# A change to a kernel

A Trainium2 kernel in raw Bass. Each change is traced through the code before it is run; then its result is given, and at the end why.

## The inputs

From the reference program:

~~~python
D_MODEL = 2048
BATCH = 1
SEQ = 256
DEPTH = 1
DEC_BATCH = 8
DEC_SEQ = 1
PAST_LEN = 1024
PAGE_SIZE = 128
EPS = 1e-6
NEG_INF = -1e30
F32 = jnp.float32
POOL_WINDOWS = (2, 4, 8, 16)
POOL_GROUP = D_MODEL // 8
POOL_WIDTH = POOL_GROUP * len(POOL_WINDOWS)
POOL_HIST = max(POOL_WINDOWS) - 1
DIL_CONFIGS = ((128, 1), (512, 4), (2048, 16))
N_DIL = len(DIL_CONFIGS)
DIL_HEAD_DIM = 128
DIL_HEADS = D_MODEL // 256
DIL_WIDTH = DIL_HEADS * DIL_HEAD_DIM
DIL_BLOCK = 128
GLA_HEADS = 4
GLA_KEY_WIDTH = D_MODEL // 2
GLA_VAL_WIDTH = D_MODEL
GLA_DK = GLA_KEY_WIDTH // GLA_HEADS
GLA_DV = GLA_VAL_WIDTH // GLA_HEADS
GLA_RANK = 16
GLA_TAU = 16.0
GLA_CHUNK = 64
N_BRANCH = 3
COL_SIZES = (POOL_WIDTH,) + (DIL_WIDTH,) * (3 * N_DIL) + (GLA_KEY_WIDTH, GLA_KEY_WIDTH, GLA_VAL_WIDTH, GLA_VAL_WIDTH, GLA_RANK, N_BRANCH * D_MODEL)
N_IN = sum(COL_SIZES)
REL_BUCKETS = 32
REL_MAX_DIST = 2048
N_REL_HEADS = N_DIL * DIL_HEADS
MEM_LEN = 256
X_HEADS = 4
D_FF = 11 * D_MODEL // 4
~~~

The reference program's inputs, by name, type and shape:

~~~text
x_prompt: float32 [1, 256, 2048]
x_sample: float32 [8, 1, 2048]
state_pool: float32 [1, 8, 15, 1024]
cache_dil1_kv: float32 [1, 8, 128, 2, 8, 128]
cache_dil2_kv: float32 [1, 8, 512, 2, 8, 128]
cache_dil3_kv: float32 [1, 8, 1024, 2, 8, 128]
state_gla: float32 [1, 8, 4, 256, 512]
cache_mem_kv: float32 [1, 8, 256, 2, 4, 256]
state_ffn_conv: float32 [1, 8, 2, 11264]
mem_prompt: float32 [1, 256, 2048]
rel_bias: float32 [32, 24]
norm_mix_pre: float32 [1, 2048]
norm_mix_post: float32 [1, 2048]
w_in: float32 [1, 2048, 22544]
pool_w: float32 [1, 4, 256, 256]
pool_scale: float32 [1, 1024]
gla_w_a2: float32 [1, 16, 1024]
gla_b_a: float32 [1, 1024]
gla_norm: float32 [1, 2048]
w_br_pool: float32 [1, 1024, 2048]
w_br_dil: float32 [1, 1024, 2048]
w_br_gla: float32 [1, 2048, 2048]
w_mix_out: float32 [1, 2048, 2048]
norm_x_pre: float32 [1, 2048]
norm_x_post: float32 [1, 2048]
norm_mem: float32 [1, 2048]
w_xq: float32 [1, 2048, 1024]
w_xkv: float32 [1, 2048, 2048]
w_xo: float32 [1, 1024, 2048]
norm_ffn_pre: float32 [1, 2048]
norm_ffn_post: float32 [1, 2048]
w_up: float32 [1, 2048, 11264]
conv_w: float32 [1, 3, 11264]
conv_b: float32 [1, 11264]
w_down: float32 [1, 5632, 2048]
~~~

## The kernel

This version passes the check below. Parts that the changes do not touch are left out, as marked.

~~~python
from contextlib import ExitStack
import numpy as np
import concourse.bass as bass
from concourse import mybir
from concourse.alu_op_type import AluOpType as ALU
F32 = mybir.dt.float32
F32R = mybir.dt.float32r
ACT = mybir.ActivationFunctionType
AX = mybir.AxisListType
ds = bass.ds
P = 128
D = 2048
NP = 256
NS = 8
T = NP + NS
# ... lines 16 to 29 left out
DSLOTS = (128, 128, 64)
CACHE = (128, 512, 1024)
SSEEN = sum(DSLOTS)
H = 8
E = 128
# ... lines 35 to 38 left out
PC_MIXPRE, PC_MIXPOST, PC_XPRE, PC_XPOST, PC_MEM, PC_FPRE, PC_FPOST = range(0, 112, 16)
PC_PSCALE, PC_BA, PC_GNORM, PC_CW, PC_CB = 112, 120, 128, 144, 408
# ... lines 41 to 51 left out
    def at(self, name, body=0):
        return self.sem, body * self.n + (self.n + self.names.index(name) + 1)
class Phase:
    def __init__(self, book, slots, outs, bodies):
        self.c0, self.slots, self.outs = book["c"], slots, outs
# ... lines 57 to 60 left out
        self.evac = book["evac"]
# ... lines 62 to 73 left out
    def before(self, b, i=0):
        return self.evac[b], i * self.outs.count(b) + (self.base[b] + 1)
def build(nc, A):
    with ExitStack() as ctx:
# ... lines 78 to 85 left out
        def at(name, shape, off, dt=F32):
            return nc.alloc_sbuf_tensor_at(name, shape, dtype=dt, offset=off, align_bytes=8)
        TB = T * 4
        W_RAW, W_HI, W_LO = (region(RING * SLOT * 4) for _ in range(3))
        R_HH, R_HL = (region(KB * TB) for _ in range(2))
        R_YH, R_YL = (region(FH * TB) for _ in range(2))
        R_M = region(KB * TB)
        R_X = region(KB * TB)
        R_CONST = region(512 * 2 + 2048)
        R_Z = region(21984)
# ... lines 96 to 105 left out
        ident = at("identity", [P, P], R_CONST)
# ... lines 107 to 109 left out
        onehot = at("onehot", [33, 3 * 383 + SSEEN + 3], R_Z + 2560)
# ... lines 111 to 149 left out
        vcache = at("v_cache", [P, 3, NS, E], R_X)
        s1 = at("scores_late", [P, 3, NP], R_X + 12288)
        s0 = at("scores_early", [P, 3, P], R_X + 15360)
        yt3, yt4 = R_YH + 8 * TB, R_YL + 8 * TB
        kcache = at("k_cache", [P, NS, E], yt3)
# ... lines 155 to 176 stand in the diff
        UW, UP, US = 400, 15, 272
        u_ctx = at("pool_context", [P, 4, UW], R_X)
        wsum = [at(f"pool_window_sums{n}", [P, 2, UW], R_X + 6400 + 3200 * n) for n in range(2)]
# ... lines 180 to 222 left out
            return (sqr, cg, cv)[t % 9 // 3][:, t % 3, :]
        bank = [ctx.enter_context(nc.psum_tensor(f"bank{b}", [P, 512], F32)) for b in range(8)]
        d_toep = nc.dram_tensor("scratch_bias", [3, 8, 384], F32, kind="Internal").ap()
# ... lines 226 to 232 stand in the diff
        slot_loaded = [sem(f"slot{r}_loaded") for r in range(RING)]
        hi_ready = sem("weights_hi_ready")
        lo_ready = sem("weights_lo_ready")
        projected = sem("slots_projected")
        evac = [sem(f"bank{b}_emptied") for b in range(3)]
        book = {"c": 0, "bank": {0: 0, 1: 0, 2: 0}, "evac": evac}
# ... lines 239 to 250 left out
        for kind, n in DB_SLOTS:
# ... lines 252 to 276 left out
        def steps(name, names):
            counted.append(Steps(sem(name), names))
            return counted[-1]
        A_SET = steps("scalar_setup", "sq0 sq2 root sx0 sx2 " + " ".join(f"hi{t}" for t in range(KB)))
        V_SET = steps("vector_setup", "sq1 var rstd sx1 par tz0 tz1 tz2 sb " + " ".join(f"lo{t}" for t in range(KB)) + " sel")
        P_SET = steps("tensor_setup", "par tz0 tz1 tz2 sb " + " ".join(f"x{t}" for t in range(KB)))
        G_SET = steps("gpsimd_setup", "ident0 ident ones neg stat keep1 keep apart rows0")
        A_PRE = steps("scalar_gate", "abs0 exp0 ln0 abs1 exp1 ln1 ea")
        DEC = [slice(0, 2), slice(2, 8)]
        V_PRE = steps("vector_gate", " ".join(f"z{t}" for t in range(8)) + " " + " ".join(
            f"min{n} scale{n} " + " ".join(f"scan{t}" for t in range(d.start, d.stop)) for n, d in enumerate(DEC)))
# ... lines 288 to 295 left out
        A_GT = steps("scalar_gla_tail", " ".join(f"sd{b}_{t}" for b in range(NS) for t in range(2))
                     + " om0 om1 om2 om3 os sq root yh0 yh1 yh2 yh3")
        V_GT = steps("vector_gla_tail", "qm " + " ".join(f"sn{b}_{t}" for b in range(NS) for t in range(2))
                     + " var rstd on osr yl0 yl1 yl2 yl3")
        P_GT = steps("tensor_gla_tail", " ".join(f"os{b}" for b in range(NS)) + " ot ssq")
        A_DIL = steps("scalar_dil", "kv0 kv1 e1 e0")
        V_DIL = steps("vector_dil", "b1_0 b0_0 qk0 b1_1 b0_1 m0 sc0 b1_2 b0_2 qk1 mx1 mx0 rc n1 n0")
# ... lines 303 to 309 stand in the diff
        V_DB = steps("vector_dil_branch", " ".join(f"add{n}" for n in range(KB)))
        A_PO = steps("scalar_pool", "h0 d0 h1 d1 h2 d2 h3 d3 " + " ".join(f"y{t}" for t in range(8)))
# ... lines 312 to 320 left out
        A_MH = steps("scalar_merged", "m0 m1 m2 m3")
        V_MH = steps("vector_merged", "m0 m1 m2 m3 zero")
# ... lines 323 to 368 left out
        A_X = steps("scalar_x", x_names({"qs": "qt", "sm": "se", "ps": "ps", "po": "om0 om1 om2 om3", "pv": "xo",
# ... lines 370 to 400 left out
        dq_st = sem("dil_q_stored")
        bs_in = sem("bias_sample_loaded")
        k_in = sem("k_cache_loaded")
        k2_in = sem("k_cache_third_group_loaded")
        v_in = sem("v_cache_loaded")
        qb_in = sem("q_spread_loaded")
        kv_st = [sem(f"kv{g}_stored") for g in range(3)]
        qs_st = [sem(f"qkv_sample{g}_stored") for g in range(3)]
# ... lines 409 to 438 left out
        def load(sp, p, j, i, parts):
            sp.wait_ge(lo_ready, p.c(j, i) * 2 + 2)
            r = p.s(j)
            for b0, nb, width, src in parts:
                sp.dma_start(raw[:, r, b0 * P:b0 * P + nb * width].rearrange("p (k n) -> p k n", n=width),
                             src.rearrange("(k p) n -> p k n", p=P)).then_inc(slot_loaded[r], 16)
# ... lines 445 to 468 left out
        def turn(out, in_, rows):
            return nc.tensor.transpose(out, in_, ident[0:rows, 0:rows])
# ... lines 471 to 475 left out
        def wait_loop(pool, *waits):
            for s, value in waits:
                pool.wait_ge(s, value)
            pool.sem_inc(gpsimd_turns, 1)
        def wait_here(sp, *waits):
            for s, value in waits:
# ... lines 482 to 487 stand in the diff
        mem_cache = A["cache_mem_kv"][0].rearrange("b (m p) v h e -> v h p b m e", p=P)
        block = ctx.enter_context(nc.Block())
        @block.sync
        def _(sp):
# ... lines 492 to 511 left out
                return [(0, 8, 2 * P, w[:, ds(i * 2 * P, 2 * P)])]
            def k_load(h, g):
                wait_here(sp, V_DT.at("sc2", h - 1) if g == 0 else V_DIL.at("sc0", h))
# ... lines 515 to 524 stand in the diff
            def dil_loads(h, first):
                for j in range(9):
                    if not first:
                        if j == 2:
                            k_load(h - 1, 1)
                        if j == 3:
                            v_load(h - 1)
                    if j == 5:
                        if first:
                            sp.wait_ge(bt_made, 48)
                            sp.wait_ge(projected, PH_DIL.c(0))
                        bias_load(h)
                    load(sp, PH_DIL, j, h, w_cols(h * E + (COL_DIL + 3 * DIL_W * (j // 3) + DIL_W * (j % 3))))
# ... lines 538 to 552 left out
                    load(sp, p_e, q, 0, pair_src(w, 6 + q))
            def dil_last(j):
                if j == 1:
                    k_load(7, 1)
                if j == 2:
                    v_load(7)
            for j in range(DR):
                load(sp, PH_DIL_G, j, 0, gate_src(1, j))
                dil_last(j)
            for j, (kind, n) in enumerate(DB_SLOTS):
                load(sp, PH_DIL_B, j, 0, pair_src(A["w_br_dil"][0], n) if kind == "pair" else gate_src(1, n))
            sp.wait_ge(*G_DT.at("st2", 7))
            sp.wait_ge(*P_DT.at("pvs", 7))
# ... lines 566 to 628 left out
        def _(pool):
# ... lines 630 to 641 left out
            pool.wait_ge(*G_SET.at("keep1"))
            nc.gpsimd.memset(scan_keep[:, 0:NP:64], 0.0).then_inc(G_SET("keep"), 1)
            nc.gpsimd.memset(g_qm[:, :, :, :], 0.0).then_inc(G_SET("apart"), 1)
            nc.gpsimd.memset(g_om[:, :], 0.0).then_inc(G_SET("rows0"), 1)
            pool.wait_ge(*V_SET.at("tz2"))
            pool.dma_start(d_toep[:, :, 0:383].rearrange("g h d -> h g d"), toep[:, :, 0:383]).then_inc(bias_stored, 16)
            pool.wait_ge(*V_SET.at("sb"))
            pool.dma_start(d_sbias[:, 0:SSEEN + 3], sbias_all[:, 0:SSEEN + 3]).then_inc(bias_stored, 16)
# ... lines 650 to 679 left out
            def v_spread(h, q):
# ... lines 681 to 683 left out
                else:
                    wait_loop(pool, V_GT.at(f"sn{2 * q - 3}_1", h))
                rows = d_vs[ds(h, 1), 2 * q:2 * q + 2, :].rearrange("a b v -> a (b v)")
                pool.dma_start(g_vb[:, 2 * r:2 * r + 2, :].rearrange("p b v -> p (b v)"),
                               rows.to_broadcast([P, 1024])).then_inc(vb_in[r], 16)
            def gla_tail(h):
                for q in range(4):
                    wait_loop(pool, V_GT.at(f"sn{2 * q + 1}_1", h))
# ... lines 692 to 702 left out
            for q in range(3):
                pool.wait_ge(ss_out[q], state_count(3 if q == 0 else q, 3))
            pool.wait_ge(S_stored, 4 * 16)
# ... lines 706 to 717 stand in the diff
                    if g or m:
# ... lines 719 to 726 stand in the diff
            def dil_body(h):
                dil_group(h, 0, G_DIL("st0"))
# ... lines 729 to 735 stand in the diff
            with pool.Fori(1, 8) as h:
                dil_tail(h - 1)
                dil_body(h)
            dil_tail(7)
            pool.wait_ge(*P_DT.at("pvs", 7))
# ... lines 741 to 753 left out
            def key_rows(n):
                pool.wait_ge(*V_KV.at(f"t{4 * n + 3}"))
                cols = slice(n * 512, n * 512 + 512)
# ... lines 757 to 793 left out
        def _(act):
# ... lines 795 to 797 left out
            for name, r0 in groups:
                src = A[name].rearrange("l (t p) -> (l t) p", p=P)
# ... lines 800 to 828 left out
            for t in range(KB):
                act.wait_ge(*P_SET.at(f"x{t}"))
                nc.scalar.activation(h_hi[:, t, :], bank[3 + t % 5][:, 0:T], ACT.Copy,
                                     scale=param(PC_MIXPRE, t)).then_inc(A_SET(f"hi{t}"), 1)
# ... lines 833 to 907 left out
            def gla_tail(k, h):
                if k < 5:
                    for b in TAIL_SEQS[k]:
                        act.wait_ge(ss_in[b // 2 % 3], state_count(b // 2, h))
                        for t in range(2):
                            st = pair_state(b)[:, t, :]
                            nc.scalar.activation(st, st, ACT.Copy, scale=la[:, ds(h * 2 + t, 1), NP + b])\
                                .then_inc(A_GT(f"sd{b}_{t}"), 1)
                if k == 5:
                    act.wait_ge(*P_GT.at("os7", h))
                    for c in range(4):
                        rows = slice(32 * c, 32 * c + NS)
# ... lines 920 to 930 left out
                if k == 8:
# ... lines 932 to 934 left out
                    for v in range(4):
                        nc.scalar.activation(y_hi[:, ds(h * 4 + v, 1), :], g_o[:, v:v + 1, :], ACT.Copy,
                                             scale=param(PC_GNORM, h * 4 + v)).then_inc(A_GT(f"yh{v}"), 1)
# ... lines 938 to 940 left out
            for j in range(GR):
# ... lines 942 to 945 left out
                nc.scalar.activation(gates[j][:, 0, :], bank[p.outs[j]][:, 0:T], ACT.Sigmoid).then_inc(evac[p.outs[j]], 1)
# ... lines 947 to 949 left out
            for j, (kind, n) in enumerate(GB_SLOTS):
                act.wait_ge(projected, p.c(j) + 1)
                if kind == "gate":
                    act.wait_ge(*p.saved(GB_SLOTS.index(("branch", n - GR))))
                    nc.scalar.activation(gates[n - GR][:, 0, :], bank[p.outs[j]][:, 0:T], ACT.Sigmoid)\
                        .then_inc(evac[p.outs[j]], 1)
                split_hi(act, p, j)
            def copy(out, in_):
                return nc.scalar.activation(out, in_, ACT.Copy)
            def dil_body(h, tail, first=False):
                p = PH_DIL
                for j in range(9):
                    g = j // 3
                    act.wait_ge(projected, p.c(j, h) + 1)
# ... lines 964 to 970 stand in the diff
                        g = (3, 8).index(j)
                        act.wait_ge(*P_DIL.at(f"kv{g}", h))
                        act.wait_ge(*G_DIL.at(f"st{g}", h - 1))
                        act.wait_ge(*P_DT.at("pv", h - 1))
                        copy(kvtok[:, g, :, :, :].rearrange("p v m e -> p (v m e)"), bank[6][:, :])\
                            .then_inc(A_DIL(f"kv{g}"), 1)
                    if j == 8:
                        for n, (sc, st, mx) in enumerate(((s1, 0, "mx1"), (s0, 1, "mx0"))):
                            act.wait_ge(*V_DIL.at(mx, h))
                            flat = sc[:, :, :].rearrange("p g k -> p (g k)")
                            nc.scalar.activation(flat, flat, ACT.Exp, bias=dst[:, st:st + 1],
                                                 accum_out=dst[:, 2 + st:3 + st]).then_inc(A_DIL(("e1", "e0")[n]), 1)
            def dil_tail(k, h):
                if k == 0:
                    act.wait_ge(*P_DT.at("kv2", h))
                    act.wait_ge(*G_DT.at("st2", h - 1))
                    copy(kvtok[:, 2, :, :, :].rearrange("p v m e -> p (v m e)"), bank[6][:, :])\
                        .then_inc(A_DT("kv2"), 1)
                if k == 1:
                    for g in (0, 2):
                        act.wait_ge(*P_DT.at(f"pt{g}", h))
                        copy(pT[:, g, :], bank[3 + g][:, 0:384]).then_inc(A_DT(f"pt{g}"), 1)
                if k == 2:
                    act.wait_ge(*P_DT.at("pv", h))
                    copy(y_hi[:, ds(h, 1), 0:NP], bank[7][:, None, 0:NP]).then_inc(A_DT("yh"), 1)
# ... lines 996 to 1001 stand in the diff
                                         accum_out=dss[:, 1:2]).then_inc(A_DT("se"), 1)
                if k == 6:
# ... lines 1004 to 1010 stand in the diff
                        rows = slice(32 * c, 32 * c + NS)
                        copy(dom[rows, :], bank[3][rows, 0:E]).then_inc(A_DT(f"om{c}"), 1)
                if k == 8:
                    act.wait_ge(*P_DT.at("pvs", h))
                    copy(y_hi[:, ds(h, 1), NP:T], bank[3][:, None, E:E + NS]).then_inc(A_DT("yhs"), 1)
# ... lines 1016 to 1019 left out
            def pair_gates(p_g, p_b, p_e, ring, tail, early=None):
                for j in range(4):
                    act.wait_ge(projected, p_g.c(j) + 1)
                    nc.scalar.activation(ring[:, j, :], bank[p_g.outs[j]][:, 0:T], ACT.Sigmoid)\
                        .then_inc(evac[p_g.outs[j]], 1)
# ... lines 1025 to 1028 left out
                with act.Fori(0, 3) as i:
                    for j in range(6):
                        act.wait_ge(projected, p_b.c(j, i) + 1)
                        if j % 3:
# ... lines 1033 to 1035 left out
                            nc.scalar.activation(ring[:, 2 * q + r, :], bank[p_b.outs[k]][:, 0:T], ACT.Sigmoid)\
                                .then_inc(evac[p_b.outs[k]], 1)
# ... lines 1038 to 1043 left out
            def dil_gate(p, j, k, n):
                act.wait_ge(projected, p.c(j) + 1)
                if n == 4:
                    act.wait_ge(*P_DT.at("qs2", 7))
                if n >= DR:
                    act.wait_ge(*p.saved(DB_OUT["pair", (n - DR) // 2, (n - DR) % 2]))
                nc.scalar.activation(gates_d[n % DR][:, :], bank[p.outs[k]][:, 0:T], ACT.Sigmoid).then_inc(evac[p.outs[k]], 1)
# ... lines 1051 to 1058 left out
            for j in range(8):
# ... lines 1060 to 1068 left out
                copy(u[:, US + 15:US + 16 * NS:16], ps[:, NP:T]).then_inc(evac[PH_PU.outs[j]], 1)
# ... lines 1070 to 1077 left out
            def pool_scaled(k):
                if k != 4:
                    return
                for t in range(8):
# ... lines 1082 to 1085 left out
                    nc.scalar.activation(y_hi[:, t, :], bank[PH_PW.outs[t]][:, 0:T], ACT.Copy,
                                         scale=param(PC_PSCALE, t)).then_inc(A_PO(f"y{t}"), 1)
# ... lines 1088 to 1171 left out
            def x_piece(w, h):
# ... lines 1173 to 1190 left out
                if w == "sm":
# ... lines 1192 to 1194 left out
                    nc.scalar.activation(ssx[:, :], bank[7][0:NS, 0:NP], ACT.Exp, scale=1.0 / 16, bias=xss[:, 1:2],
                                         accum_out=xss[:, 2:3]).then_inc(A_X(f"se_{h}"), 1)
# ... lines 1197 to 1317 left out
        def _(pe):
# ... lines 1319 to 1359 left out
            def gla_head(h, tail):
                p = PH_GLA
                for j in range(12):
# ... lines 1363 to 1399 left out
                    def inter(name):
                        for v in range(4):
                            for t in range(2):
                                mm = nc.tensor.matmul(bank[5][:, v * P:v * P + P], g_S[:, t, v * P:v * P + P],
                                                      g_qt[:, t, P:NP], start=False, stop=v == 3 and t == 1,
                                                      skip_group_check=True)
# ... lines 1406 to 1422 left out
            def gla_tail(k, h):
                if 1 <= k < 6:
                    for b in TAIL_SEQS[k - 1]:
                        pe.wait_ge(*V_GT.at(f"sn{b}_1", h))
# ... lines 1427 to 1460 left out
            def y_ready(n):
                return V_GT.at("yl3", 2) if n < 12 else V_GT.at(f"yl{n - 12}", 3)
# ... lines 1463 to 1465 left out
            def dil_scores(h, g):
                p = PH_DIL
                pe.wait_ge(*p.saved(3 * g + 1, h))
                if g == 0:
                    pe.wait_ge(*A_DT.at("pt2", h - 1))
                    pe.wait_ge(*V_DT.at("pt1", h - 1))
                else:
                    pe.wait_ge(*V_DIL.at(f"b0_{g - 1}", h))
                q, k = qkvT[:, 3 * g, :], qkvT[:, 3 * g + 1, :]
# ... lines 1475 to 1478 left out
            def dil_turn(h, g, st):
                pe.wait_ge(*PH_DIL.saved(3 * g + 2, h))
                pe.wait_ge(*(A_DT.at("kv2", h - 1) if g == 0 else A_DIL.at(f"kv{g - 1}", h)))
                for v in range(2):
                    for m in range(2):
                        mm = turn(bank[6][:, (2 * v + m) * P:(2 * v + m + 1) * P],
# ... lines 1485 to 1493 stand in the diff
                    if j == 5:
                        pe.wait_ge(*V_DIL.at("qk0", h))
# ... lines 1496 to 1500 left out
            def dil_tail(k, h, last=False):
                if k == 0:
                    dil_turn(h, 2, P_DT)
                if k == 1:
                    pe.wait_ge(*V_DIL.at("n0", h))
                    pe.wait_ge(*V_DT.at("yls", h - 1))
                    for g in range(3):
                        for n, src in enumerate((s0[:, g, :], s1[:, g, 0:P], s1[:, g, P:NP])):
                            mm = turn(bank[3 + g][:, n * P:n * P + P], src, P)
                        mm.then_inc(P_DT(f"pt{g}"), 1)
                if k == 2:
                    pe.wait_ge(*A_DT.at("kv2", h))
                    pe.wait_ge(*V_DT.at("qk2", h))
                    pe.wait_ge(*A_DT.at("pt2", h))
                    pe.wait_ge(*V_DT.at("pt1", h))
                    for g in range(3):
                        nc.tensor.matmul(bank[7][:, 0:NP], kvtok[:, g, 1, 0, :], pT[:, g, 0:NP], start=g == 0, stop=False,
                                         skip_group_check=True)
                        mm = nc.tensor.matmul(bank[7][:, P:NP], kvtok[:, g, 1, 1, :], pT[:, g, NP:384], start=False,
                                              stop=g == 2, skip_group_check=True)
                    mm.then_inc(P_DT("pv"), 1)
# ... lines 1522 to 1545 stand in the diff
                                                  start=g == 0 and b < 4, stop=g == 2 and b >= 4)
# ... lines 1547 to 1557 stand in the diff
                dil_body(h, lambda k: dil_tail(k, h - 1))
            def pair_products(p_g, p_b, p_e, x_hi, x_lo, tail, ready):
                for j in range(4):
# ... lines 1561 to 1579 left out
            for j, (kind, n) in enumerate(DB_SLOTS):
                for r in range(2 if kind == "pair" else 1):
                    mm = product(pe, PH_DIL_B, j, DB_OUT[kind, n, r], 0,
                                 over(y_hi, y_lo, 8, r * P, 0, 2 * P) if kind == "pair" else H_BLOCKS, fresh=r == 0,
                                 each=(lambda b: V_DT.at("yls", 6 + b // 7)) if j + r == 0 else None)
                mm.then_inc(projected, 1)
            def new_rows(g):
# ... lines 1587 to 1590 left out
                for t in range(2):
                    u = u_ctx[:, 2 * (g % 2) + t, :]
                    turn(out[0:15, t * P:t * P + P], u[:, UP + NP - 15:UP + NP], P)
                    mm = turn(out[0:NS, NP + t * P:NP + t * P + P], u[:, US + 15:US + 16 * NS:16], P)
# ... lines 1595 to 1657 left out
            def kv_turn(n):
# ... lines 1659 to 1661 left out
                src = kT[n // 4][:, n % 4, :] if n < 8 else kvr[:, n % 2, :]
# ... lines 1663 to 1867 left out
        def _(dve):
# ... lines 1869 to 1885 left out
            nc.vector.tensor_copy(sbias_all[:, 0:SSEEN + 3], bank[6][0:8, 0:SSEEN + 3]).then_inc(V_SET("sb"), 1)
# ... lines 1887 to 1923 left out
            def gla_head(h, tail):
                p = PH_GLA
                for j in range(12):
# ... lines 1927 to 1976 left out
                    if j == 10:
                        dve.wait_ge(*P_GLA.at("u1", h))
                        dve.wait_ge(*V_GLA.at("S0_1", h))
                        for t in range(2):
                            nc.vector.scalar_tensor_tensor(
                                out=g_S[:, t, :], in0=g_S[:, t, :], scalar=g_dec[:, t, 3:4], in1=bank[6 + t][:, :],
                                op0=ALU.mult, op1=ALU.add).then_inc(V_GLA(f"S1_{t}"), 1)
            def gla_tail(k, h):
# ... lines 1985 to 1989 left out
                if k < 5:
                    for b in TAIL_SEQS[k]:
                        dve.wait_ge(vb_in[b // 2 % 2], h * 32 + (b // 4 * 16 + 16))
                        dve.wait_ge(*A_GT.at(f"sd{b}_1", h))
                        for t in range(2):
                            st = pair_state(b)[:, t, :]
                            nc.vector.scalar_tensor_tensor(out=st, in0=g_vb[:, b % 4, :],
                                                           scalar=g_ks[:, ds(h * 2 + t, 1), b], in1=st,
                                                           op0=ALU.mult, op1=ALU.add).then_inc(V_GT(f"sn{b}_{t}"), 1)
                if k == 7:
# ... lines 2000 to 2005 left out
                    nc.vector.tensor_tensor(g_o[:, :, :], g_o[:, :, :], g_rstd[:, None, :].to_broadcast([P, 4, T]),
# ... lines 2007 to 2009 left out
                if k == 8:
                    dve.wait_ge(*V_GT.at("osr", h))
                    for v in range(4):
                        dve.wait_ge(*A_GT.at(f"yh{v}", h))
                        row = ds(h * 4 + v, 1)
                        nc.vector.scalar_tensor_tensor(out=y_lo[:, row, :], in0=g_o[:, v:v + 1, :],
                                                       scalar=param(PC_GNORM, h * 4 + v),
                                                       in1=y_hi[:, row, :].bitcast(F32),
                                                       op0=ALU.mult, op1=ALU.subtract).then_inc(V_GT(f"yl{v}"), 1)
# ... lines 2019 to 2028 left out
            for j, (kind, n) in enumerate(GB_SLOTS):
                dve.wait_ge(projected, p.c(j) + 1)
                if kind == "branch":
                    dve.wait_ge(*(PH_GLA_G.saved(n) if n < GR else p.saved(GB_SLOTS.index(("gate", n)))))
                    nc.vector.tensor_tensor(merged[:, n:n + 1, :], gates[n % GR][:, :, :], bank[p.outs[j]][:, None, 0:T],
                                            ALU.mult).then_inc(evac[p.outs[j]], 1)
                split_lo(dve, p, j)
            SC = float(E) ** -0.5
            def dil_bias(h, g):
# ... lines 2038 to 2041 left out
                nc.vector.scalar_tensor_tensor(out=s1[:, g, :], in0=late, scalar=SC, in1=btab[:, g, :],
                                               op0=ALU.mult, op1=ALU.add).then_inc(V_DIL(f"b1_{g}"), 1)
                nc.vector.scalar_tensor_tensor(out=s0[:, g, :], in0=bank[5][:, g * P:g * P + P], scalar=SC,
                                               in1=btab[:, g, P:NP], op0=ALU.mult, op1=ALU.add)\
                    .then_inc(V_DIL(f"b0_{g}"), 1)
# ... lines 2047 to 2057 stand in the diff
                nc.vector.tensor_reduce(sct[0:n, g, :], kcache[0:n, :, :], AX.X, ALU.add).then_inc(st(f"sc{g}"), 1)
            def dil_body(h, tail):
                p = PH_DIL
# ... lines 2061 to 2073 stand in the diff
                    if j == 8:
                        dve.wait_ge(*V_DIL.at("b0_2", h))
                        for n, sc in enumerate((s1, s0)):
# ... lines 2077 to 2084 left out
            def dil_tail(k, h):
                if k == 0:
                    dil_qk(h, 2, V_DT, G_DT.at("st2", h - 1))
                if k == 1:
                    dve.wait_ge(*P_DT.at("pt1", h))
                    nc.vector.tensor_copy(pT[:, 1, :], bank[4][:, 0:384]).then_inc(V_DT("pt1"), 1)
                    dil_cached(h, 1, V_DT)
                if k == 2:
                    dve.wait_ge(*A_DT.at("yh", h))
# ... lines 2094 to 2122 stand in the diff
                    nc.vector.reciprocal(dss[:, 2:3], dss[:, 1:2]).then_inc(V_DT("src"), 1)
# ... lines 2124 to 2133 stand in the diff
                    nc.vector.tensor_tensor(y_lo[:, row, NP:T], bank[3][:, None, E:E + NS],
                                            y_hi[:, row, NP:T].bitcast(F32), ALU.subtract).then_inc(V_DT("yls"), 1)
            nc.vector.memset(psT[:, :, :, :], 0.0).then_inc(V_DS("apart"), 1)
            nc.vector.memset(dom[:, :], 0.0).then_inc(V_DS("rows0"), 1)
            nc.vector.tensor_reduce(dsel[:, :], ident[:, :].rearrange("p (c r) -> p r c", r=32)[:, 0:NS, :], AX.X, ALU.add)\
# ... lines 2139 to 2142 left out
            def pair_sums(p_g, p_b, p_e, ring, tmp, tail, B, E_, early=None):
# ... lines 2144 to 2151 left out
                def pair(p, j, k, i, g0, n, S, s0, gate_wait):
                    dve.wait_ge(projected, p.c(j, i) + 1)
                    for r in range(2):
                        dve.wait_ge(*gate_wait(g0 + r))
                        if S is E_ and s0 == 0:
                            dve.wait_ge(*B.at(f"add{r + 2}", 2))
                        else:
                            dve.wait_ge(*S.at(f"add{(s0 + r + 2) % 4}", i if s0 else i - 1))
                        nc.vector.tensor_tensor(tmp[:, r, :], ring[:, g0 + r, :], bank[p.outs[k + r]][:, 0:T], ALU.mult)\
                            .then_inc(evac[p.outs[k + r]], 1)
                        dve.wait_ge(*p.saved(k + r, i))
                        m = merged[:, ds(n + r, 1), :]
                        nc.vector.tensor_tensor(m, m, tmp[:, r:r + 1, :], ALU.add).then_inc(S(f"add{s0 + r}"), 1)
# ... lines 2165 to 2179 left out
            for j, (kind, q) in enumerate(DB_SLOTS):
                if kind == "pair":
                    p = PH_DIL_B
                    dve.wait_ge(projected, p.c(j) + 1)
                    for r in range(2):
                        n, k = 2 * q + r, DB_OUT["pair", q, r]
                        dve.wait_ge(*(PH_DIL_G.saved(n) if n < DR else p.saved(DB_OUT["gate", n, 0])))
                        if q:
                            dve.wait_ge(*V_DB.at(f"add{n - 2}"))
                        nc.vector.tensor_tensor(dtmp[:, r, :], gates_d[n % DR][:, :], bank[p.outs[k]][:, 0:T], ALU.mult)\
                            .then_inc(evac[p.outs[k]], 1)
                        dve.wait_ge(*p.saved(k))
                        nc.vector.tensor_tensor(merged[:, n:n + 1, :], merged[:, n:n + 1, :], dtmp[:, r:r + 1, :], ALU.add)\
                            .then_inc(V_DB(f"add{n}"), 1)
# ... lines 2194 to 2209 left out
            for j in range(8):
# ... lines 2211 to 2218 left out
                src = u
                dve.wait_ge(*A_PO.at(f"h{g}"))
                for k in range(g + 1):
# ... lines 2222 to 2226 left out
                    src = wsum[k % 2]
# ... lines 2228 to 2345 left out
            def cached(h, b, mt):
                dve.wait_ge(*x_loaded_cache("k", h, b // 4))
                keys = x_buffer("k", h)[:, b, mt, :]
                return nc.vector.tensor_tensor_reduce(
                    out=keys, in0=keys, in1=bank[5 + (b // 2) % 2][:, (b % 2) * NP:(b % 2 + 1) * NP],
                    scale=1.0, scalar=0.0, op0=ALU.mult, op1=ALU.add, accum_out=xsct[:, mt, b:b + 1])
# ... lines 2352 to 2564 left out
def kernel(**inputs):
# ... lines 2566 to 2569 left out
    for name in _INS + ["onehot"]:
        a = np.ascontiguousarray(inputs[name]) if name != "onehot" else bias_onehot()
        arrays[f"in_{name}"] = a
        A[name] = nc.dram_tensor(f"in_{name}", a.shape, mybir.dt.from_np(a.dtype), kind="ExternalInput").ap()
    for name, shape in _OUTS:
        A[name] = nc.dram_tensor(f"out_{name}", shape, F32, kind="ExternalOutput").ap()
# ... lines 2576 to 2578 left out
~~~

## The check

Each version is built for the chip and then run in the instruction-level simulator with its race detector on. The run must end, and the outputs must be finite and agree with the reference within bounds. A version can fail by a data race, a semaphore race, a deadlock, NaN or inf, wrong values, a read of memory that it has not written, or a refusal by the build. The simulator fills memory that was never written with NaN and refuses most reads of bytes that still belong to an earlier tile.

## Change 1, to the kernel above

~~~diff
--- before.py
+++ after.py
@@ -155,22 +155,19 @@
         qspread = at("q_spread", [P, NS, E], yt3 + 4096)
         kvtok = at("kv_tokens", [P, 3, 2, 2, E], yt3 + 8192)
         pT = at("probs_turned", [P, 3, 384], yt4)
-        qkvs = at("qkv_sample", [NS, 3, 384], yt4 + 4608)
+        qkvs = at("qkv_sample", [3 * NS, 3, E], yt4 + 4608)
         btab = at("bias_table", [P, 3, NP], yt4 + 9216)
         bsamp = at("bias_sample", [NS, 324], yt4 + 12288)
-        qkvT = at("qkv", [P, 9, T], R_Z)
+        qkvT = at("qkv", [P, 9, NP], R_Z)
+        qkvsT = at("qkv_of_samples", [P, 9, NS], R_Z + 9216)
         gates2 = at("gates_pool", [P, 4, T], R_Z + 9504)
         DR = 9
         gates_d = [at(f"gate_dil{n}", [P, T], R_Z + (9504 + n * TB if n < 4 else (n - 4) * TB)) for n in range(DR)]
         ssamp = at("scores_sample", [NS, 324], R_Z + 13728)
-        vnew = at("v_new", [NS, 3, E], R_Z + 15040)
-        qk_junk = at("qk_product", [NS, E], R_Z + 16576)
         sct = at("scores_sample_slots", [P, 3, NS], R_Z + 17088)
         psT = at("probs_sample_apart", [P, 3, NS, NS], R_Z + 19552)
         dom = at("o_sample_tokens", [P, E], R_Z + 20320)
         dsel = at("sum_of_column_tiles", [P, NS], R_Z + 20832)
-        pdiag = at("new_key_probs", [NS, 3, NS], R_Z + 17280)
-        snew = at("new_key_scores", [NS, 4], R_Z + 17376)
         dst = at("softmax_stats", [P, 8], R_Z + 17392)
         dss = at("softmax_stats_sample", [NS, 4], R_Z + 17424)
         dtmp = at("gated_dil", [P, 2, T], R_Z + 17440)
@@ -226,7 +223,7 @@
         d_sbias = nc.dram_tensor("scratch_sample_bias", [8, 324], F32, kind="Internal").ap()
         d_vs = nc.dram_tensor("scratch_gla_v", [4, NS, 512], F32, kind="Internal").ap()
         d_btab = nc.dram_tensor("scratch_bias_table", [3, 8, P, NP], F32, kind="Internal").ap()
-        d_q = nc.dram_tensor("scratch_dil_q", [8, 3, NS, E], F32, kind="Internal").ap()
+        d_qkv = nc.dram_tensor("scratch_dil_qkv", [8, 3, 3, NS, E], F32, kind="Internal").ap()
         THREE = [0, 1, 2]
         GATE_BANKS = [0, 1, 2, 0]
         PAIR_BANKS = [1, 2, 0, 1, 2, 0, 2, 0]
@@ -303,7 +300,7 @@
         P_DIL = steps("tensor_dil", "s_0 kv0 qs0 s_1 s_2 kv1 qs1")
         G_DIL = steps("gpsimd_dil", "st0 st1")
         A_DT = steps("scalar_dil_tail", "kv2 pt0 pt2 yh se ps0 ps1 om0 om1 om2 om3 yhs")
-        V_DT = steps("vector_dil_tail", "qk2 pt1 m1 sc1 yl nw0 nw1 nw2 vn m2 sc2 sb sbn smx src sn dg0 dg1 dg2 yls")
+        V_DT = steps("vector_dil_tail", "qk2 pt1 m1 sc1 yl m2 sc2 sb smx src sn yls")
         P_DT = steps("tensor_dil_tail", "kv2 qs2 pt0 pt1 pt2 pv sct pst po pvs")
         V_DS = steps("vector_dil_setup", "apart rows0 sel")
         G_DT = steps("gpsimd_dil_tail", "st2")
@@ -482,6 +479,10 @@
                 sp.wait_ge(s, value)
             sp.sem_inc(sp_turns, 1)
         caches = [A[f"cache_dil{g + 1}_kv"][0] for g in range(3)]
+        ROWS = (DSLOTS[0], DSLOTS[1], DSLOTS[2] + 3)
+        NEW = slice(DSLOTS[2], DSLOTS[2] + 3)
+        def new_row(kind, h):
+            return d_qkv[ds(h, 1), kind].rearrange("a g b e -> (a g) b e")
         def cache_rows(g, kv, h):
             n = DSLOTS[g]
             return caches[g][:, 0:CACHE[g]:DILS[g], kv, ds(h, 1), :].rearrange("b s a e -> s b (a e)"), n
@@ -515,10 +516,11 @@
                 src, n = cache_rows(g, 0, h)
                 sp.dma_start(kcache[0:n, :, :], src).then_inc(k_in, 16)
             def v_load(h):
-                wait_here(sp, P_DT.at("po", h - 1))
+                wait_here(sp, P_DT.at("po", h - 1), (dq_st, h * 48 + 48))
                 for g in range(3):
                     src, n = cache_rows(g, 1, h)
                     sp.dma_start(vcache[0:n, g, :, :], src).then_inc(v_in, 16)
+                sp.dma_start(vcache[NEW, 2, :, :], new_row(2, h)).then_inc(v_in, 16)
             def bias_load(h):
                 wait_here(sp, V_DIL.at("b0_2", h - 1))
                 sp.dma_start(btab[:, :, :], d_btab[:, ds(h, 1)].rearrange("g a q k -> q (g a) k")).then_inc(bt_in, 16)
@@ -706,12 +708,14 @@
             def dil_group(h, g, step):
                 new = A[f"dil{g + 1}_s"][0]
                 wait_loop(pool, (V_DT if g == 2 else V_DIL).at(f"qk{g}", h))
-                pool.dma_start(d_q[ds(h, 1), g].rearrange("a b e -> (a b) e"), qkvs[:, g, 0:E]).then_inc(dq_st, 16)
+                pool.dma_start(d_qkv[ds(h, 1), :, g].rearrange("a v b e -> (a v) b e"), qkvs[:, g, :]).then_inc(dq_st, 16)
                 wait_loop(pool, (dq_st, h * 48 + (16 * g + 16)), V_DT.at("m2", h - 1) if g == 0
                           else V_DIL.at("m0", h) if g == 1 else V_DT.at("m1", h))
-                row = d_q[ds(h, 1), g].rearrange("a b e -> a (b e)")
-                pool.dma_start(qspread[:, :, :].rearrange("p b e -> p (b e)"), row.to_broadcast([P, NS * E]))\
+                row, n = d_qkv[ds(h, 1), 0, g].rearrange("a b e -> a (b e)"), DSLOTS[g]
+                pool.dma_start(qspread[0:n, :, :].rearrange("p b e -> p (b e)"), row.to_broadcast([n, NS * E]))\
                     .then_inc(qb_in, 16)
+                if g == 2:
+                    pool.dma_start(qspread[NEW, :, :], new_row(0, h)).then_inc(qb_in, 16)
                 wait_loop(pool, (A_DT if g == 2 else A_DIL).at(f"kv{g}", h))
                 dst_p = A[f"dil{g + 1}_p"][0, 0]
                 for m in range(2):
@@ -719,8 +723,8 @@
                         t0 = m * P if g else 0
                         pool.dma_start(dst_p[t0:t0 + P, :, ds(h, 1), :].rearrange("t v a e -> t v (a e)"),
                                        kvtok[:, g, :, m, :]).then_inc(kv_st[g], 16)
-                pool.dma_start(new[:, 0, :, ds(h, 1), :].rearrange("b v a e -> b v (a e)"),
-                               qkvs[:, g, E:3 * E].rearrange("b (v e) -> b v e", e=E)).then_inc(qs_st[g], 16)
+                pool.dma_start(new[:, 0, :, ds(h, 1), :].rearrange("b v a e -> v b (a e)"),
+                               qkvs[NS:3 * NS, g, :]).then_inc(qs_st[g], 16)
                 for s, v in ((kv_st[g], h * (32 if g else 16) + (32 if g else 16)), (qs_st[g], h * 16 + 16)):
                     pool.wait_ge(s, v)
                 pool.sem_inc(step, 1)
@@ -729,7 +733,7 @@
                 dil_group(h, 1, G_DIL("st1"))
             def dil_tail(h):
                 dil_group(h, 2, G_DT("st2"))
-                wait_loop(pool, V_DT.at("sbn", h - 1))
+                wait_loop(pool, V_DT.at("sb", h - 1))
                 pool.dma_start(bsamp[:, 0:SSEEN + 3], d_sbias[ds(h, 1), 0:SSEEN + 3].to_broadcast([NS, SSEEN + 3]))\
                     .then_inc(bs_in, 16)
             dil_body(0)
@@ -964,7 +968,8 @@
                     if first and j == 0:
                         act.wait_ge(*PH_GLA_B.saved(len(GB_SLOTS) - 1))
                     act.wait_ge(*(P_DT if g == 2 else P_DIL).at(f"qs{g}", h - 1))
-                    copy(qkvT[:, j, :], bank[p.outs[j]][:, 0:T]).then_inc(evac[p.outs[j]], 1)
+                    copy(qkvsT[:, j, :], bank[p.outs[j]][:, NP:T])
+                    copy(qkvT[:, j, :], bank[p.outs[j]][:, 0:NP]).then_inc(evac[p.outs[j]], 1)
                     split_hi(act, p, j, h)
                     tail(j)
                     if j in (3, 8):
@@ -996,6 +1001,8 @@
                     act.wait_ge(*V_DT.at("sc1", h))
                     src, n = cache_rows(2, 0, h)
                     act.dma_start(kcache[0:n, :, :], src).then_inc(k2_in, 16)
+                    act.wait_ge(dq_st, h * 48 + 48)
+                    act.dma_start(kcache[NEW, :, :], new_row(1, h)).then_inc(k2_in, 16)
                 if k == 5:
                     act.wait_ge(*V_DT.at("smx", h))
                     nc.scalar.activation(ssamp[:, 0:SSEEN + 3], ssamp[:, 0:SSEEN + 3], ACT.Exp, bias=dss[:, 0:1],
@@ -1004,7 +1011,7 @@
                     act.wait_ge(*P_DT.at("pst", h))
                     apart = psT[:, :, :, :].rearrange("p g b c -> p g (b c)")[:, :, 0:NS * NS:NS + 1]
                     copy(apart[:, 0:2, :], bank[7][:, 0:16].rearrange("p (g b) -> p g b", b=NS)).then_inc(A_DT("ps0"), 1)
-                    copy(apart[0:64, 2, :], bank[7][0:64, 16:24]).then_inc(A_DT("ps1"), 1)
+                    copy(apart[0:ROWS[2], 2, :], bank[7][0:ROWS[2], 16:24]).then_inc(A_DT("ps1"), 1)
                 if k == 7:
                     act.wait_ge(*P_DT.at("po", h))
                     for c in range(4):
@@ -1485,9 +1492,7 @@
                                   qkvT[:, 3 * g + 1 + v, m * P:m * P + P], P)
                 mm.then_inc(st(f"kv{g}"), 1)
                 pe.wait_ge(*(V_DT.at("yl", h - 1) if g == 0 else A_DT.at("ps1", h - 1) if g == 1 else V_DIL.at("qk1", h)))
-                for v in range(3):
-                    mm = turn(bank[7][0:NS, v * P:v * P + P], qkvT[:, 3 * g + v, NP:T], P)
-                mm.then_inc(st(f"qs{g}"), 1)
+                turn(bank[7][0:3 * NS, 0:E], qkvsT[:, 3 * g:3 * g + 3, :].rearrange("p v b -> p (v b)"), P).then_inc(st(f"qs{g}"), 1)
             def dil_body(h, tail):
                 for j in range(9):
                     product(pe, PH_DIL, j, j, h, H_BLOCKS).then_inc(projected, 1)
@@ -1522,24 +1527,23 @@
                 if k == 5:
                     pe.wait_ge(*V_DT.at("sc2", h))
                     for g in range(3):
-                        n = DSLOTS[g]
+                        n = ROWS[g]
                         mm = turn(bank[7][0:NS, g * P:g * P + n], sct[0:n, g, :], n)
                     mm.then_inc(P_DT("sct"), 1)
                 if k == 6:
                     pe.wait_ge(*V_DT.at("sn", h))
+                    pe.wait_ge(*G_SET.at("ident"))
                     for g in range(3):
-                        n = DSLOTS[g]
-                        mm = nc.tensor.matmul(bank[7][0:n, NS * g:NS * g + NS], ssamp[:, g * P:g * P + n],
-                                              ident[0:NS, 0:NS], start=True, stop=True)
+                        n = ROWS[g]
+                        mm = turn(bank[7][0:n, NS * g:NS * g + NS], ssamp[:, g * P:g * P + n], NS)
                     mm.then_inc(P_DT("pst"), 1)
                 if k == 7:
                     pe.wait_ge(*A_DT.at("ps1", h))
-                    pe.wait_ge(*V_DT.at("dg2", h))
-                    pe.wait_ge(v_in, h * 48 + 48)
+                    pe.wait_ge(v_in, h * 64 + 64)
                     if not last:
                         pe.wait_ge(*V_DIL.at("b1_1", h + 1))
                     for g in range(3):
-                        n = DSLOTS[g]
+                        n = ROWS[g]
                         for b in range(NS):
                             r = 32 * (b % 4)
                             mm = nc.tensor.matmul(bank[3][r:r + NS, 0:E], psT[0:n, g, b, :], vcache[0:n, g, b, :],
@@ -1547,11 +1551,8 @@
                     mm.then_inc(P_DT("po"), 1)
                 if k == 8:
                     pe.wait_ge(*A_DT.at("om3", h))
-                    for g in range(3):
-                        nc.tensor.matmul(bank[3][:, E:E + NS], vnew[:, g, :], pdiag[:, g, :], start=g == 0, stop=False,
-                                         skip_group_check=True)
-                    nc.tensor.matmul(bank[3][:, E:E + NS], dom[:, :], dsel[:, :], start=False, stop=True,
-                                     skip_group_check=True).then_inc(P_DT("pvs"), 1)
+                    nc.tensor.matmul(bank[3][:, E:E + NS], dom[:, :], dsel[:, :], start=True, stop=True)\
+                        .then_inc(P_DT("pvs"), 1)
             dil_body(0, lambda k: None)
             pe.wait_ge(*V_DS.at("sel"))
             with pe.Fori(1, 8) as h:
@@ -2047,11 +2048,11 @@
             def dil_qk(h, g, st, saved):
                 dve.wait_ge(*(P_DT if g == 2 else P_DIL).at(f"qs{g}", h))
                 dve.wait_ge(*saved)
-                nc.vector.tensor_copy(qkvs[:, g, :], bank[7][0:NS, 0:384]).then_inc(st(f"qk{g}"), 1)
+                nc.vector.tensor_copy(qkvs[:, g, :], bank[7][0:3 * NS, 0:E]).then_inc(st(f"qk{g}"), 1)
             def dil_cached(h, g, st):
-                n = DSLOTS[g]
-                dve.wait_ge(qb_in, h * 48 + (16 * g + 16))
-                dve.wait_ge(*((k2_in, h * 16 + 16) if g == 2 else (k_in, h * 32 + (16 * g + 16))))
+                n = ROWS[g]
+                dve.wait_ge(qb_in, h * 64 + (16, 32, 64)[g])
+                dve.wait_ge(*((k2_in, h * 32 + 32) if g == 2 else (k_in, h * 32 + (16 * g + 16))))
                 nc.vector.tensor_tensor(kcache[0:n, :, :], kcache[0:n, :, :], qspread[0:n, :, :], ALU.mult)\
                     .then_inc(st(f"m{g}"), 1)
                 dve.wait_ge(*st.at(f"m{g}", h))
@@ -2061,13 +2062,11 @@
                 for j in range(9):
                     split_lo(dve, p, j, h)
                     if j == 3:
-                        dve.wait_ge(*V_DT.at("vn", h - 1))
                         dil_qk(h, 0, V_DIL, G_DIL.at("st0", h - 1))
                     tail(j)
                     if j % 3 == 2:
                         dil_bias(h, j // 3)
                     if j == 8:
-                        dve.wait_ge(*V_DT.at("vn", h - 1))
                         dil_qk(h, 1, V_DIL, G_DIL.at("st1", h - 1))
                     if j == 5:
                         dil_cached(h, 0, V_DIL)
@@ -2094,29 +2093,16 @@
                     row = ds(h, 1)
                     nc.vector.tensor_tensor(y_lo[:, row, 0:NP], bank[7][:, None, 0:NP], y_hi[:, row, 0:NP].bitcast(F32),
                                             ALU.subtract).then_inc(V_DT("yl"), 1)
-                    dve.wait_ge(*V_DT.at("qk2", h))
-                    for g in range(3):
-                        if g:
-                            dve.wait_ge(*V_DT.at(f"nw{g - 1}", h))
-                        nc.vector.tensor_tensor_reduce(out=qk_junk[:, :], in0=qkvs[:, g, 0:E], in1=qkvs[:, g, E:2 * E],
-                                                       scale=1.0, scalar=0.0, op0=ALU.mult, op1=ALU.add,
-                                                       accum_out=snew[:, g:g + 1]).then_inc(V_DT(f"nw{g}"), 1)
-                    dve.wait_ge(*P_DT.at("pvs", h - 1))
-                    nc.vector.tensor_copy(vnew[:, :, :], qkvs[:, :, 2 * E:3 * E]).then_inc(V_DT("vn"), 1)
                 if k == 3:
                     dil_cached(h, 2, V_DT)
                 if k == 5:
                     dve.wait_ge(*P_DT.at("sct", h))
-                    dve.wait_ge(*V_DT.at("nw2", h))
                     dve.wait_ge(bs_in, h * 16 + 16)
                     dve.wait_ge(*P_DT.at("pst", h - 1))
-                    nc.vector.scalar_tensor_tensor(out=ssamp[:, 0:SSEEN], in0=bank[7][0:NS, 0:SSEEN], scalar=SC,
-                                                   in1=bsamp[:, 0:SSEEN], op0=ALU.mult, op1=ALU.add)\
+                    nc.vector.scalar_tensor_tensor(out=ssamp[:, 0:SSEEN + 3], in0=bank[7][0:NS, 0:SSEEN + 3], scalar=SC,
+                                                   in1=bsamp[:, 0:SSEEN + 3], op0=ALU.mult, op1=ALU.add)\
                         .then_inc(V_DT("sb"), 1)
-                    nc.vector.scalar_tensor_tensor(out=ssamp[:, SSEEN:SSEEN + 3], in0=snew[:, 0:3], scalar=SC,
-                                                   in1=bsamp[:, SSEEN:SSEEN + 3], op0=ALU.mult, op1=ALU.add)\
-                        .then_inc(V_DT("sbn"), 1)
-                    dve.wait_ge(*V_DT.at("sbn", h))
+                    dve.wait_ge(*V_DT.at("sb", h))
                     nc.vector.tensor_reduce(dss[:, 0:1], ssamp[:, 0:SSEEN + 3], AX.X, ALU.max, negate=True)\
                         .then_inc(V_DT("smx"), 1)
                     dve.wait_ge(*A_DT.at("se", h))
@@ -2124,10 +2110,6 @@
                     dve.wait_ge(*V_DT.at("src", h))
                     nc.vector.tensor_scalar(ssamp[:, 0:SSEEN + 3], ssamp[:, 0:SSEEN + 3], dss[:, 2:3], None, ALU.mult)\
                         .then_inc(V_DT("sn"), 1)
-                    dve.wait_ge(*V_DT.at("sn", h))
-                    for g in range(3):
-                        nc.vector.tensor_scalar(pdiag[:, g, :], ident[0:NS, 0:NS], ssamp[:, SSEEN + g:SSEEN + g + 1],
-                                                None, ALU.mult).then_inc(V_DT(f"dg{g}"), 1)
                 if k == 8:
                     dve.wait_ge(*A_DT.at("yhs", h))
                     row = ds(h, 1)
~~~

### Trace

1. The diff, in order.
 - Buffers: `qkvs` becomes [24,3,128]. `qkvT` shrinks to [P,9,256], and `qkvsT` [P,9,8] sits at R_Z+9216. `vnew`, `qk_junk`, `pdiag`, `snew` go.
 - DRAM: `d_q` becomes `d_qkv` [8,3,3,8,128].
 - V_DT loses nw0-2, vn, sbn and dg0-2.
 - New `ROWS` = (128,128,67), `NEW` = 64:67, `new_row`.
 - SP: `v_load` gains a wait on `dq_st` and a fourth DMA (`v_in` 64 per head).
 - Pool: stores all of q, k, v; spreads q to n rows plus the NEW rows (`qb_in` 64 per head); stores `new` from partitions 8:24; waits on `sb`.
 - ACT: two evacuating copies; a second DMA on `k2_in` (32 per head); `ps1` over 67 rows.
 - PE: one sample transpose into bank 7; `sct`/`pst` over ROWS; `po` and `pvs` reworked.
 - DVE: `dil_qk`, `dil_cached` and the softmax reworked; the new-key work goes.

2. Space. `qkvT` is 9·256·4 = 9216 bytes. `qkvsT` is 288 bytes, ending at 9504 where `gates2` starts. `qkvs` takes 1536 bytes from yt4+4608, below `btab` at yt4+9216. `gates_d[4..8]` occupy R_Z+0 to 5280, inside the dead `qkvT`, and `dil_gate` waits for `P_DT.at("qs2", 7)`. No overlap.

3. Could PE read `qkvsT` early? `copy(qkvsT[:, j, :], ...)` carries no increment; the next copy increments `evac`. The Trainium skill's PSUM page calls the ScalarE queue strict FIFO. Both copies read the same bank on one engine, and the increment belongs to the later one. Before writing, ACT waits for `qs{g}` of h-1, the last PE reader. PE waits for slot 3g+2 to be saved before `dil_turn`, which covers slots 3g and 3g+1 too. Closed on queue order.

4. Sample transpose. `qkvsT[:, 3g:3g+3, :]` is contiguous [128,24], so bank 7 gets [24,128] with row v·8+b. `qk{g}` copies rows 0:24, columns 0:128. The store to `d_qkv[h, :, g]` runs v, b, e: the same order. `qkvs[8:24]` is k then v, and `new` is rearranged to v, b, e. The DMA pairs [24,128] with [3,8,128], and [16,128] with [2,8,128]. Element counts and order agree, and the SBUF side steps partitions only in dim 0. Whether the builder demands equal shapes is not printed; it remains an open risk.

5. New-key rows. `new_row(0,h)` puts q of group g, sample b at `qspread[64+g, b]`; kinds 1 and 2 do the same for `kcache` and `vcache[...,2,...]`. Scores land in column 256+64+g = 320+g, the old `SSEEN + g` column. `sb` now scales and biases all 323 columns. `psT[64:67]` is zeroed at setup, and its diagonal is filled by `ps1`. The matmul over 67 rows adds the new values in `po`, so `pvs` needs only `dom` and `dsel`. The values match the old sum.

6. Counts. At h=0, `qb_in` is awaited at 16, 32, 64; at h=3 at 208, 224, 256; at h=7 at 464, 480, 512. Group 1's spread follows `m0` and group 2's follows `m1`, so early DMAs cannot fill a wait. `k2_in` 32 per head covers both DMAs; `v_in` 64 covers four. `dq_st` stores are each awaited by Pool before the next.

7. Bank 7 and the removed waits. `sct` waits for `sc2`, which follows `qk0` and `yl` on DVE. `pst` waits for `sn`, after `sb` has read the scores. `qkvs` is reused after `st{g}`, whose Pool waits cover both DMA reads. With `nw` and `vn` gone, no other printed reader of `qkvs` is left unordered. `pst` as a transpose has out [67,8], in [8,67] and an 8×8 identity: legal, fp32 in and out. Step closed.

8. Does the new SP wait close a cycle? `v_load` now waits for `(dq_st, h * 48 + 48)`. In `dil_loads(h)` SP calls `v_load(h - 1)` at j = 3, before `load(sp, PH_DIL, 3, h, ...)`. So at h=1 SP has issued slots (1,0), (1,1), (1,2), then waits for `dq_st` ≥ 48.
 The third 16 comes from Pool's `dil_group(0, 2, ...)`, after `V_DT.at("qk2", 0)`. DVE makes `qk2` of head 0 in `dil_tail(0, 0)`, called from `tail(j)` at j=0 of body 1. Directly before it stands `split_lo(dve, p, j, h)` with j=0, h=1. If that split needs slot (1,3), DVE waits for SP and SP for DVE.

9. Which slot does that split prepare? The helper's body is left out. `load` waits on `lo_ready` and fills `raw[:, r, ...]`, and raw, hi and lo each have RING slots. A load of 8 blocks by 256 suggests 8192 bytes per slot. With KB=16 and FH taken as 22, the other regions total 33792+46464+33792+3072+21984 = 139104 bytes. The Trainium skill's SBUF page gives about 208 KiB usable; the remaining 73,700 or so hold three slots of 3·8192 = 24576 (73728). RING = 3 fits, with next to nothing to spare.
 ACT waits for `projected` c+1 before `split_hi(act, p, j, h)`: the product that has just released hi/lo slot r. Refilling that slot means splitting c+3, here (1,3). This is an inference from the ring, not a printed line; a lookahead of two would escape the cycle.

10. Follow that reading at h=1. PE finishes product (1,0). DVE enters `split_lo` for slot (1,3) and waits for its load. SP stands in `v_load(0)` waiting for `dq_st` ≥ 48, which stays at 32. Pool waits for `qk2` of head 0, which DVE has not reached. All four stop. The old wait was only `P_DT.at("po", h - 1)`, for the previous head's tail, which ran a body earlier. `dil_last` has the same shape: `v_load(7)` precedes load 3 of PH_DIL_G.

11. Does ACT's new wait on `dq_st` add a second cycle? It follows `V_DT.at("sc1", h)`, which DVE reaches after `qk2`. Pool's group-2 store waits only for `qk2` and work of earlier groups. No cycle there.

12. Weighing. Values, counts and buffer reuse close. First in rank is the SP cycle: certain on every schedule if the split runs three slots ahead, as the ring size and the release wait suggest. Behind it stands the unequal DMA shape, a possible build refusal. The forecast is a hang at the first `v_load` of the loop, with the unseen split helper as the main doubt.

Verdict before the run: it deadlocks (chance of passing: 36 in 100).

### Result

The version deadlocked.

~~~text
DeadlockException: Deadlock detected!
simulate(): machine quiescent with 8 timeline(s) still parked — deadlock:
  Core 0: DVE waits for ACT, ACT waits for SP, SP waits for PL, PL waits for DVE.
  The program has branches, so an instruction said to be still to come may never run.
  Core 0: DVE is stuck at I-19512 (TensorTensor, kernel.py:434): weights_hi_ready (Sem103) is 186 and must be >= 187. ACT I-3120 (Activation, kernel.py:428) would add 1, but ACT is stuck at it; 303 more instructions would add to it.
  Core 0: ACT is stuck at I-3120 (Activation, kernel.py:428): slot0_loaded (Sem100) is 496 and must be >= 512. SP I-473 (DMACopy, kernel.py:440) adds 16 on each pass of its loop, and SP is stuck in that loop at I-523; 41 more instructions would add to it.
  Core 0: SP is stuck at I-523 (EventSemaphore, just before kernel.py:522): dil_q_stored (Sem201) is 32 and must be >= 48. PL I-1847 (DMACopy, kernel.py:711) would add 16, but comes 2 instructions after I-1840, where PL is stuck; 3 more instructions would add to it.
  Core 0: PL is stuck at I-1840 (EventSemaphore, just before kernel.py:711): vector_dil_tail (Sem129) is 12 and must be >= 13. DVE I-19525 (TensorCopy, kernel.py:2051) would add 1, but comes 5 instructions after I-19512, where DVE is stuck; 23 more instructions would add to it.
  Core 0: PE is stuck at I-9550 (EventSemaphore, just before kernel.py:1522): scalar_dil_tail (S
~~~

## Trying a fix

Steps 8 to 10 found it. SP at I-523 wants dil_q_stored 48 and has 32, PL wants vector_dil_tail 13, DVE weights_hi_ready 187, ACT slot0_loaded 512: the added wait in v_load. The slot is likely slot 3. dil_last has the same order. The message is cut at PE.

~~~diff
--- before.py
+++ after.py
@@ -530,5 +530,5 @@
                         if j == 2:
                             k_load(h - 1, 1)
-                        if j == 3:
+                    if j == 4:
                             v_load(h - 1)
                     if j == 5:
@@ -557,5 +557,5 @@
                 if j == 1:
                     k_load(7, 1)
-                if j == 2:
+                if j == 3:
                     v_load(7)
             for j in range(DR):
~~~

SP now issues slot 3 before it waits, in the loop and after it. ACT and DVE can finish that split, DVE reaches qk2, Pool stores group 2, and dq_st reaches its count. The v load still precedes slot 7, and po comes late in the tail. Counts and space stay. The main risks are a split that runs further ahead than three slots, and a race in the sample path that the deadlock hid. Chance of passing: 77 in 100.

The patched version was refused by the build.

~~~text
IndexError: For AP AP { tensor: Py(0x7f368d964720), offset: Int(0), ap: BoxedI64Pairs([[262144, 8], [2048, 128], [1024, 2], [128, 8], [1, 128]]), const_val: None, runtime_checks: RuntimeChecks(None), dep_tracking_offset: None }, index DynSlice for dimension 3 may be out of range: dim.start bounded by [Some(-1), -1] may be negative. This range may be overly conservative - you can refine it with nc.s_assert_within/ge/le()
  line 542, in _: dil_loads(0, True)
  line 533, in dil_loads: v_load(h - 1)
  line 521, in v_load: src, n = cache_rows(g, 1, h)
  line 488, in cache_rows: return caches[g][:, 0:CACHE[g]:DILS[g], kv, ds(h, 1), :].rearrange("b s a e -> s b (a e)"), n
~~~

### A second try, on top of the first

The first patch fell short by an indentation slip; the run never began, so its cause is neither confirmed nor refuted. The message gives dil_loads(0, True), line 542, calling v_load(h - 1) at line 533, then cache_rows with ds(h, 1), whose start is bounded by -1. Before the patch the call stood under `if not first:`. The patch wrote `if j == 4:` one level further left, level with `if not first:`, so the guard ended after k_load(h - 1, 1). With h = 0 and first True, v_load(-1) was then built: an index before the first head, for a load of a head that does not exist. The repair has to put the test back under the guard and keep slot 3 ahead of the wait. The edit in dil_last, with j == 3, kept its level and stays.

~~~diff
--- before.py
+++ after.py
@@ -530,5 +530,5 @@
                         if j == 2:
                             k_load(h - 1, 1)
-                    if j == 4:
+                        if j == 4:
                             v_load(h - 1)
                     if j == 5:
~~~

The guard again skips v_load in the first body, so no index is negative. In the loop slot 3 is issued before the wait for dq_st, so the split and qk2 can go on, Pool can store group 2, and SP is released. Counts of v_in and dq_st are unchanged. The remaining risks are a split that looks further ahead than three slots, or a race in the sample path that neither run has reached. Chance of passing: 80 in 100.

The patched version passed the check.

The passing run confirms that with slot 3 issued first the cycle is gone, in the loop and after it; a chip was not tried. The patch cures the fault and keeps the change. The three cache loads of `v_load` also move behind slot 3, and they still wait for `dq_st`, which the `NEW` row alone needs. That `load` 3 feeds the blocked split was inferred from left-out lines. Neither moved call was tested alone.

## Why change 1 failed

The rule comes from the code and the message: each engine runs its stream in order, so a wait placed ahead of a load blocks that load and all that needs it. Before the change `v_load` waited only for `P_DT.at("po", h - 1)`, work of the previous body's tail, which needs no later load. A chip would hang too: the Trainium skill's hang page lists unsatisfiable semaphore waits as a cause.

The trace in hindsight. Steps 8 to 10 decided it, and their cycle holds. Steps 8 and 10 pass over ACT, and step 10 is false where it has DVE wait for the load: in the message DVE waits for ACT's hi split, and ACT is the one that waits for the load. Step 9 rested on left-out lines and on FH guessed as 22; the message supports its ring of three: 186 at two per slot is 93, 496/16 is 31, and 93/31 is 3. Step 8 also took it from left-out lines that DVE's printed `tail(j)` at j=0 of body 1 runs `dil_tail(0, 0)`; `qk2` five instructions after the stuck one bears it out. Step 4's shape doubt is settled: the failing version built, and the patched version keeps those DMAs and passed. Step 3 leaned on queue order; the passing run keeps that copy pair. Step 7's transposes for `pst` were not shown by the failing run, whose first cycle came before them; the patched version keeps all three and passed. Step 10's second place, `v_load(7)` before load 3, was not reached in the failing version, and the patched version moves it too.

To carry over. When a wait is added to an engine that also issues a prefetch ring's loads, find which load follows it, how many slots ahead the consumers split, and whether the awaited event, or anything that it needs, lies behind that split in a consumer's program order.
